# A change to a kernel

A Trainium2 kernel in raw Bass. Each change is traced through the code before it is run; then its result is given, and at the end why.

## The inputs

From the reference program:

~~~python
D_MODEL = 1024
BATCH = 1
SEQ = 256
DEPTH = 2
GRID_W = 64
Q_BLOCK = 128
HEAD_DIM = 64
ROPE_THETA = 10000.0
EPS = 1e-6
NEG_INF = -1e30
A_HEADS = 8
A_KV_HEADS = 2
B_HEADS = 8
B_BRANCHES = ((128, 1), (512, 4), (2048, 16))
NUM_BUCKETS = 32
REL_MAX_DISTANCE = 1024
C_HEADS = 16
C_Q_RANK = 256
C_KV_RANK = 128
C_NOPE_DIM = 64
C_ROPE_DIM = 32
C_V_DIM = 64
D_FF = 4 * D_MODEL
A_Q_W = A_HEADS * HEAD_DIM
A_KV_W = A_KV_HEADS * HEAD_DIM
B_W = B_HEADS * HEAD_DIM
AB_IN_W = A_Q_W + 2 * A_KV_W + 3 * B_W
AB_OUT_IN = A_Q_W + B_W
C_DOWN_W = C_Q_RANK + C_KV_RANK + C_ROPE_DIM
C_QK_DIM = C_NOPE_DIM + C_ROPE_DIM
C_OUT_IN = C_HEADS * C_V_DIM
N_EVEN = (DEPTH + 1) // 2
N_ODD = DEPTH // 2
N_EVEN_2 = (DEPTH + 1) // 2
N_ODD_2 = DEPTH // 2
MIX_WIDTH = D_MODEL
HALF = MIX_WIDTH // 2
ML_HEADS = 4
ML_HD = HALF // ML_HEADS
ML_CHUNK = 64
FOX_HEADS = 8
FOX_HD = HALF // FOX_HEADS
FOX_QBLOCK = 128
SSM_HEADDIM = 64
SSM_HEADS = HALF // SSM_HEADDIM
SSM_GROUPS = 2
SSM_CONV = 4
def setup_inputs(seed=0):
    out = dict(first_inputs(seed))
    for name, value in second_inputs(seed + 1).items():
        if name != "x":
            out[name + "_2"] = value
    return out
def setup_inputs(seed=0):
    import zlib
    import numpy as np
    out = dict(_drawn_inputs(seed))
    spreads = {}
    factors = {'norm_mix_g': 7.033,
     'a_q_norm_g': 8.0,
     'a_k_norm_g': 8.0,
     'c_q_norm_g': 8.0,
     'c_kv_norm_g': 8.0,
     'ev_ml_norm_2': 8.0,
     'od_conv_b_2': 8.0,
     'od_d_skip_2': 8.0,
     'od_ssm_norm_2': 8.0,
     'od_pool_b_2': 8.0,
     'od_pool_scale_2': 3.003,
     'ffn_conv_b_2': 6.512}
    for name, (base, spread) in spreads.items():
        noise = np.random.default_rng([zlib.crc32(name.encode()), seed]).standard_normal(out[name].shape)
        drawn = base * np.exp(spread * noise) if base else spread * noise
        out[name] = __import__('jax').numpy.asarray(drawn.astype(out[name].dtype))
    for name, factor in factors.items():
        out[name] = (out[name] * factor).astype(out[name].dtype)
    return out
~~~

## The kernel

This version passes the check below. Parts that the changes do not touch are left out, as marked.

~~~python
import math
from contextlib import ExitStack
import numpy as np
import concourse.bass as bass
import concourse.mybir as mybir
F32 = mybir.dt.float32
F32R = mybir.dt.float32r
ACT = mybir.ActivationFunctionType
ALU = mybir.AluOpType
AX = mybir.AxisListType
P = 128
T = 256
TT = T // P
# ... lines 14 to 19 left out
RMS_EPS, LN_EPS = 1e-6, 1e-5
ALPHA = 4.0 ** 0.25
RAW, CUT = 3, 4
AHEAD = 3
CW = 2048
# ... lines 25 to 31 stand in the diff
START, _n = {}, 0
for _name, _k in STREAM:
    START[_name] = _n
    _n += _k
CHUNKS = _n
PARTS = [("mix_g", 16), ("mlp_g", 16), ("final_g", 8), ("aq_g", 1), ("aq_gs", 1), ("ak_g", 1), ("ak_gs", 1),
# ... lines 38 to 45 left out
NPAR = _n
# ... lines 47 to 53 left out
def build(nc, x, stream, params, consts, onehot, logc, relb, evb_row, ln_rows, pool_w, pool_mat, vec_row, vec_scratch, out):
    with ExitStack() as ctx:
# ... lines 56 to 58 left out
        def S(name):
            if name not in sems:
                sems[name] = ctx.enter_context(nc.semaphore(name))
            return sems[name]
        bank = [ctx.enter_context(nc.psum_tensor(f"bank{b}", [P, 512], F32)) for b in range(8)]
        raw = sb("raw", [P, RAW, CW])
        w_hi = sb("w_hi", [P, CUT, 8, 256], F32R)
        w_lo = sb("w_lo", [P, CUT, 8, 256], F32R)
        xs = sb("xs", [P, DT, 2, T], F32R)
        xs_hi, xs_lo = xs[:, :, 0, :], xs[:, :, 1, :]
        h = sb("h", [P, DT, T])
        par = sb("par", [P, NPAR])
# ... lines 71 to 75 left out
        tb = sb("tb", [P, 2, 512])
# ... lines 77 to 92 left out
        sq = carve(2048, "p (k t) -> p k t", t=T)
        yb = carve(2048, "p (k t) -> p k t", t=T)
        prob = carve(1024, "p (b n) -> p b n", b=2)
        probT = carve(1024, "p (b n) -> p b n", b=2)
        prob3 = [prob[:, 0, :], prob[:, 1, :], tb[:, 0, :]]
        prob4 = [prob[:, 0, :], prob[:, 1, :], tb[:, 0, :], tb[:, 1, :]]
        r_q, eps_col = small[:, 24:40], small[:, 16:18]
        mixer = used[0]
        qa = carve(1536, "p (k t) -> p k t", t=T)
        qb = carve(2048, "p (k t) -> p k t", t=T)
# ... lines 103 to 109 stand in the diff
        vc = carve(2048, "p (s n) -> p s n", s=TT)
        used[0] = mixer
        ef = carve(5120, "p (k t) -> p k t", t=T)
        ve = carve(2048, "p (s n) -> p s n", s=TT)
        evb = yb.rearrange("p k t -> p (k t)")[:, 0:1024]
# ... lines 115 to 138 left out
        r_bc, eps_s, r_col = rstd[:, :], mu[:, :], small[:, 60:62]
# ... lines 140 to 152 left out
        def pc(name, i=0, rows=P):
            return par[0:rows, COL[name] + i:COL[name] + i + 1]
        def cc(name, n, rows=P):
            return con[0:rows, CC[name]:CC[name] + n]
        eye, ones = cc("eye", 128), cc("ones", 128)
        def over(ap, n, where=1):
            if where == 1:
                return ap.unsqueeze(1).to_broadcast([ap.shape[0], n, ap.shape[1]])
            return ap.unsqueeze(2).to_broadcast([ap.shape[0], ap.shape[1], n])
# ... lines 162 to 170 left out
        fills = [0] * 8
# ... lines 172 to 174 left out
        made = {}
        def claim(pe, key):
            while turn[0] % 8 >= rotating[0]:
                turn[0] += 1
            b = turn[0] % 8
            turn[0] += 1
            return claim_bank(pe, key, b)
        def claim_bank(pe, key, b):
            if fills[b]:
                pe.wait_ge(S(f"bank{b}_drained"), fills[b])
# ... lines 185 to 188 left out
        def filled(ins, key):
            b = made[key][0]
            fcount[b] += 1
            ins.then_inc(S(f"bank{b}_filled"), 1)
            made[key][2:] = [f"bank{b}_filled", fcount[b]]
        def filled_by_chunk(key, c):
            made[key][2:] = ["chunk_used", c + 1]
        def full(eng, key):
            b, _, s, n = made[key]
            eng.wait_ge(S(s), n)
            return bank[b]
        def drained(ins, key):
            return ins.then_inc(S(f"bank{made[key][0]}_drained"), 1)
# ... lines 202 to 207 stand in the diff
            mm = nc.tensor.matmul
            def chunk(c):
                pe.wait_ge(S("w_lo_ready"), c + 1)
                return w_hi[:, c % CUT], w_lo[:, c % CUT]
            def used_up(ins):
                ins.then_inc(S("chunk_used"), 1)
            def three(out, lh, ll, rh, rl, start, stop):
                mm(out, lh, rh, start=start, stop=False, skip_group_check=True)
                mm(out, lh, rl, start=False, stop=False, skip_group_check=True)
                return mm(out, ll, rh, start=False, stop=stop, skip_group_check=True)
            def dense(name, rows, first=0, tiles=2, wait=None, pairs=False, tiles_in=tuple(range(8)), between=lambda i: None,
                      after=lambda i: None, src=(xs_hi, xs_lo)):
                for i in range(first, rows):
                    c = START[name] + i
                    hi, lo = chunk(c)
                    o = claim(pe, (name, i))
                    nt = tiles if i == rows - 1 else 2
                    stepwise = i == 0 and wait is not None
                    order = [(j, k) for k in tiles_in for j in range(nt)] if stepwise else \
                        [(j, k) for j in range(nt) for k in range(8)]
                    for j, k in order:
                        if not stepwise and (j, k) == (1, 0):
                            between(i)
                        if stepwise and pairs and j == 0 and k % 2 == 0:
                            pe.wait_ge(S("xs_ready"), XS[wait] - 3 + tiles_in.index(k) // 2)
                        if stepwise and not pairs and j == 0:
                            pe.wait_ge(S("xs_ready"), XS[wait] - 7 + tiles_in.index(k))
                        s = slice(j * P, (j + 1) * P)
                        last = three(o[:, j * T:(j + 1) * T], hi[:, k, s], lo[:, k, s], src[0][:, k, :],
                                     src[1][:, k, :], start=(k == tiles_in[0] and not j) if stepwise else k == 0, stop=(k == 7))
                    used_up(last)
                    filled_by_chunk((name, i), c)
                    after(i)
            def dense_beside(name, rows, first=0, wait=None, tiles_in=tuple(range(8))):
                for i in range(first, rows):
                    c = START[name] + i
                    hi, lo = chunk(c)
                    o = [claim(pe, (name, i)), claim(pe, (name, i, "second"))]
                    stepwise = i == 0 and wait is not None
                    order = [(j, k) for k in tiles_in for j in range(2)] if stepwise else [(j, k) for j in range(2) for k in range(8)]
                    for j, k in order:
                        if stepwise and j == 0 and k % 2 == 0:
                            pe.wait_ge(S("xs_ready"), XS[wait] - 3 + tiles_in.index(k) // 2)
                        s = slice(j * P, (j + 1) * P)
                        mm(o[j][:, :], hi[:, k, s], xs[:, k, :, :].rearrange("p a t -> p (a t)"), start=(k == tiles_in[0]), stop=False,
                           skip_group_check=True)
# ... lines 254 to 259 left out
            def half_piece(name, part, j, src):
                c = START[name] + 2 * part + j // 4
                hi, lo = half_views(c)
                key = (name, part, j // 2)
# ... lines 264 to 275 left out
            def last_half(name, i, src, wait, sums=lambda: None):
                c = START[name] + 2
                hi, lo = half_views(c)
# ... lines 279 to 287 left out
                hi, lo = half_views(c + 1)
# ... lines 289 to 314 left out
            def down_by_tokens(name, kt, ready, i):
                chunks, o = 2 * kt // 4, {}
                for c in range(chunks):
                    hi, lo = half_views(START[name] + c)
                    steps = [(u, t) for u in range(4) for t in range(TT)] if c < chunks - 1 else \
                        [(u, t) for t in range(TT) for u in range(4)]
                    for u, t in steps:
                        n, k = divmod(4 * c + u, kt)
                        key = (name, 2 * n + t)
# ... lines 324 to 334 left out
            def token_major(name, blocks, wait):
                for n in range(blocks):
                    o = [claim(pe, (name, n, t)) for t in range(TT)]
                    for kb in range(2):
                        c = START[name] + 2 * n + kb
                        hi, lo = chunk(c)
                        hi = hi.rearrange("p a b -> p (a b)").rearrange("p (k n) -> p k n", k=4)
                        lo = lo.rearrange("p a b -> p (a b)").rearrange("p (k n) -> p k n", k=4)
# ... lines 343 to 350 left out
            def down(name, kt, ready, per, after):
                for c in range(kt * 4 // 8):
                    hi, lo = chunk(START[name] + c)
                    for u in range(8 * c, 8 * c + 8):
                        n, k = divmod(u, kt)
                        if n == 0 and k % per == 0:
                            pe.wait_ge(S("hidden_ready"), ready + k // per + 1)
# ... lines 358 to 369 left out
            def token_sums(i):
                o = claim(pe, ("ssq", i))
                pe.wait_ge(S("squares_summed"), i + 1)
                for j in range(2):
                    last = mm(o[:, 0:T], ones, squares[:, j * T:(j + 1) * T], start=(j == 0), stop=(j == 1))
                if i in (0, 2, 4):
                    for t in range(TT):
                        for j in range(2):
                            last = mm(o[:, T + t:T + t + 1], squares[:, j * T + t * P:j * T + (t + 1) * P], ones[:, 0:1],
                                      start=(j == 0), stop=(j == 1))
                filled(last, ("ssq", i))
            def project(name, wait):
                dense(name, 4, wait=wait, src=(xo_hi, xo_lo))
# ... lines 383 to 425 stand in the diff
                o = claim(pe, ("vb", n)) if t == 0 else bank[made[("vb", n)][0]]
                s = slice(t * P, (t + 1) * P)
                for k in range(8):
                    last = three(o[:, t * T:(t + 1) * T], xs_hi[:, k, s], xs_lo[:, k, s], hi[:, k, :], lo[:, k, :],
                                 start=(k == 0), stop=(k == 7))
# ... lines 431 to 437 stand in the diff
            def b_tile(n, j):
                c = START["b_qk"] + n if n < 3 else START["b_qk3"]
                hi, lo = chunk(c)
                o = claim(pe, ("b_qk", n)) if j == 0 else bank[made[("b_qk", n)][0]]
                s = slice(j * P, (j + 1) * P)
                for k in range(8):
                    last = three(o[:, j * T:(j + 1) * T], hi[:, k, s], lo[:, k, s], xs_hi[:, k, :], xs_lo[:, k, :],
# ... lines 445 to 448 left out
            def first_half(name, m, wait):
                c = START[name] + m // 2
                hi, lo = (x.rearrange("p a b -> p (a b)").rearrange("p (j k n) -> p j k n", j=4, k=4) for x in chunk(c))
                if m == 0:
                    pe.wait_ge(S("xs_ready"), XS[wait] - 4)
# ... lines 454 to 464 left out
            def second_half(name, k, wait, tiles):
                c = START[name] + 2 + (k - 4) // 2
                hi, lo = (x.rearrange("p a b -> p (a b)").rearrange("p (k j n) -> p k j n", k=2, j=8) for x in chunk(c))
                pe.wait_ge(S("xs_ready"), XS[wait] - 7 + k)
# ... lines 469 to 481 left out
            def pair_scores(name, p, q, k, gate=None):
                o = [claim(pe, (name, "S", 2 * p + e)) for e in range(2)]
                last = [None, None]
                for t in range(TT):
                    for e in range(2):
                        i = 2 * p + e
                        last[e] = mm(o[e][:, t * T:(t + 1) * T], q(i)[:, t * P:(t + 1) * P], k(i), start=gate is None or t == 0,
                                     stop=gate is None, skip_group_check=gate is not None)
                if gate:
                    for t in range(TT):
                        for e in range(2):
                            row, rows = gate(2 * p + e)
                            last[e] = mm(o[e][:, t * T:(t + 1) * T], row, rows, start=False, stop=(t == 1), skip_group_check=True)
                for e in range(2):
                    filled(last[e], (name, "S", 2 * p + e))
# ... lines 497 to 505 left out
            def pair_values(name, p, base, v, probT=probT):
                for e in range(2):
                    evacuated(pe, (name, "T", 2 * p + e))
                o = claim(pe, (name, "O", p))
                for s in range(TT):
                    for e in range(2):
                        last = mm(o[64 * e:64 * e + 64, 0:T], v(2 * p + e, s), probT[:, e, s * T:(s + 1) * T],
                                  start=(s == 0), stop=(s == 1))
                last.then_inc(S("pair_pv"), 1)
                made[(name, "O", p)][2:] = ["pair_pv", base // 2 + p + 1]
            def ab_step(p):
                if p < 4:
                    pe.wait_ge(S("qa_ready"), p // 2 + 1)
                    pe.wait_ge(S("ka_ready"), 1)
# ... lines 520 to 526 stand in the diff
                    b_tile(0, 0)
                elif p < 4:
                    b_tile(p - 1, 1)
                elif p == 4:
                    v_tile(1, 1)
# ... lines 532 to 549 left out
                elif p == 8:
                    second_half("ab_out", 6, "ab", range(4))
                if p == 1:
                    evacuated(pe, "va")
                elif p in (5, 7):
                    evacuated(pe, ("vb", (p - 5) // 2))
# ... lines 556 to 562 stand in the diff
                    second_half("ab_out", 7, "ab", range(8))
            for p in range(9):
                ab_step(p)
            def opened(name, wait, banks, sums):
                for i in range(4):
# ... lines 568 to 570 left out
                    hi, lo = (x.rearrange("p a b -> p (a b)").rearrange("p (k j n) -> p k j n", k=2, j=8) for x in chunk(c))
                    pe.wait_ge(S("xs_ready"), XS[wait] - 3 + i)
# ... lines 573 to 588 left out
            dense("c_down", 3, tiles=1, wait="n2", pairs=True, between=lambda c: token_sums(2) if c == 1 else None)
# ... lines 590 to 599 left out
            def uq(n):
                c = START[f"c_uq{n // 4}"]
                hi, lo = (x.rearrange("p a b -> p (a b)").rearrange("p (k n) -> p k n", k=2) for x in chunk(c))
# ... lines 603 to 613 left out
            def kn(n):
                hi, lo = (x.rearrange("p a b -> p (a b)") for x in chunk(START["c_ukv"]))
# ... lines 616 to 621 left out
            def c_values(n):
                c = START["c_ukv"]
                hi, lo = (x.rearrange("p a b -> p (a b)") for x in chunk(c))
# ... lines 625 to 894 left out
        def _(act):
            af = nc.scalar.activation
            chain = [0]
            def link(ins):
                chain[0] += 1
                ins.then_inc(S("act_chain"), 1)
                act.wait_ge(S("act_chain"), chain[0])
            def cut(c):
                if c >= CHUNKS:
                    return
                act.wait_ge(S(f"raw{c % RAW}"), 16 * (c // RAW + 1))
                if c >= CUT:
                    act.wait_ge(S("chunk_used"), c - CUT + 1)
                af(w_hi[:, c % CUT].rearrange("p a b -> p (a b)"), raw[:, c % RAW, :], ACT.Copy)\
                    .then_inc(S("w_hi_ready"), 1)
# ... lines 910 to 918 left out
            def high_pair(n, src, g):
                for j in range(2):
                    ins = af(xs_hi[:, 2 * n + j, :], src[:, j * T:(j + 1) * T], ACT.Copy,
                             scale=pc(g[0], g[1] + 2 * n + j))
                ins.then_inc(S("xs_hi"), 1)
            def square_pair(n, src):
                af(sums[:, :] if n == 0 else squares, src, ACT.Square).then_inc(S("pair_squared"), 1)
# ... lines 926 to 965 left out
            def norm(i):
                g, b, p0 = ln_par(i)
                for t in range(TT):
# ... lines 969 to 974 left out
                    if i == 8:
                        key = last_piece(i, 0, t)
                        drained(af(token_half(0, t), by_tile(bank[made[key][0]][:, :]), ACT.Identity, **factor), key)
                        continue
                    key = last_piece(i, 1, t)
                    o = bank[made[key][0]]
                    for n in PAIRS if t == 0 else (0, 1):
                        src = token_pair(n, t) if n < 2 else by_tile(o[:, (n - 2) * T:(n - 1) * T])
# ... lines 983 to 987 left out
                def affine(n):
                    o = full(act, ("turn", i, n))
                    for j in range(2):
                        k = 2 * n + j
                        af(o[:, j * T:(j + 1) * T], o[:, j * T:(j + 1) * T], ACT.Identity, bias=pc(b, p0 + k),
                           scale=pc(g, p0 + k)).then_inc(S("affine_act"), 1)
# ... lines 994 to 1006 left out
            def mlp(name, opened=False):
                hb = HT[name]
                def high(i):
                    act.wait_ge(S("squared"), SQ[name] + i + 1)
                    af(hT_hi[:, 2 * i:2 * i + 2, :].rearrange("p a b -> p (a b)"), bank[made[(name, i)][0]][:, :],
                       ACT.Copy).then_inc(S("hidden_hi"), 1)
                for i in range(17):
                    if i >= 1:
                        high(i - 1)
                    if i < 16:
# ... lines 1017 to 1019 left out
                        if opened and i < 6:
# ... lines 1021 to 1023 left out
                            af(tb[:, i % 2, :], o[:, :], ACT.Relu).then_inc(S("relu"), 1)
                        else:
                            evacuated(act, (name, i, "second"))
                            af(o[:, :], tb[:, i % 2, :], ACT.Relu).then_inc(S("relu"), 1)
# ... lines 1028 to 1030 left out
            def gated(name, layer):
                def first(i):
# ... lines 1033 to 1035 left out
                    for j in range(2):
                        t = 22 * j + i
                        af(gate[i % 2][:, j * T:(j + 1) * T], tb[:, i % 2, j * T:(j + 1) * T], ACT.Identity,
                           bias=pc("fcb", 44 * layer + t), scale=pc("fcw", 132 * layer + 88 + t)).then_inc(S("tap2"), 1)
# ... lines 1040 to 1042 left out
                for i in range(23):
# ... lines 1044 to 1046 left out
                    if i >= 1:
# ... lines 1048 to 1050 left out
                        af(hT_hi[:, a, :], gate[a % 2][:, 0:T], ACT.Copy).then_inc(S("hidden_hi"), 1)
# ... lines 1052 to 1057 left out
                        load_rows(n)
            def chunks(name, n):
                for i in range(n):
                    cut(START[name] + i + AHEAD)
# ... lines 1062 to 1098 stand in the diff
            warm(ACT.Exp)
            act.wait_ge(S("vec_stored"), 16)
            for t in range(TT):
                for a in range(4):
                    src = bass.AP(vec_scratch.tensor, 255 - P * t - 32 * a, [[511, 32], [512 * 32, 8], [1, T]])
                    act.dma_start(biasB[32 * a:32 * a + 32, :, t, :], src).then_inc(S("bias_loaded"), 16)
            def v_copies(n):
# ... lines 1106 to 1108 left out
                drained(ins, ("vb", n))
# ... lines 1110 to 1114 left out
                    pair_exps("AB", p, 0, lambda i, t: r_q[:, 2 * i + t:2 * i + t + 1])
                elif p < 8:
                    pair_exps("AB", p, 0)
# ... lines 1118 to 1140 left out
            for n, g in enumerate([("cq_g", 0), ("ckv_g", 0)]):
# ... lines 1142 to 1144 left out
                ins.then_inc(S("xs_hi"), 1)
                act.wait_ge(S("xs_ready"), XS["cq"] - 1 + n)
                drained(af(c_sq[:, 2 * n:2 + n, :].rearrange("p a b -> p (a b)"), o[:, 0:(2 - n) * T], ACT.Square),
# ... lines 1148 to 1339 left out
        def _(dve):
            v = nc.vector
            chain = [0]
            def link(ins):
                chain[0] += 1
                ins.then_inc(S("dve_chain"), 1)
                dve.wait_ge(S("dve_chain"), chain[0])
            xh = [0]
            def rest(dst, src, hi):
                xh[0] += 1
                dve.wait_ge(S("xs_hi"), xh[0])
                return v.tensor_tensor(dst, src, hi.bitcast(F32), ALU.subtract)
            def low_pair(n, src, g):
                xh[0] += 1
                dve.wait_ge(S("xs_hi"), xh[0])
                for j in range(2):
                    k = 2 * n + j
                    ins = v.scalar_tensor_tensor(xs_lo[:, k, :], src[:, j * T:(j + 1) * T], pc(g[0], g[1] + k),
                                                 xs_hi[:, k, :].bitcast(F32), ALU.mult, ALU.subtract)
                ins.then_inc(S("xs_ready"), 1)
# ... lines 1360 to 1397 left out
            def norm(i, factor=None):
                def piece(n, t):
# ... lines 1400 to 1415 left out
                    at = 12 * t + 6 * n
# ... lines 1417 to 1451 left out
                key = last_piece(i, 1, 1)
# ... lines 1453 to 1483 left out
            def fold(name, i):
                for j, key in enumerate([(name, i), (name, i, "second")]):
                    o = full(dve, key)
                    ins = v.tensor_reduce(tb[:, i % 2, j * T:(j + 1) * T], o[:, :].rearrange("p (a t) -> p t a", a=2), AX.X, ALU.add)
                    if j or name in HT2:
                        drained(ins, key)
            def mlp(name, norm_of):
                hb = HT[name]
                def low(i):
# ... lines 1493 to 1498 left out
                    v.engine_nop().then_inc(S("hidden_ready"), 1)
                for i in range(17):
# ... lines 1501 to 1504 left out
                    if i < 16:
                        dve.wait_ge(S("relu"), SQ[name] + i + 1)
                        o = bank[made[(name, i)][0]]
                        v.tensor_tensor(o[:, :], tb[:, i % 2, :], o[:, :], ALU.mult).then_inc(S("squared"), 1)
                    if i == 2:
                        inverse_square(norm_of)
            def gated(name, layer):
                hb, tp = HT[name], TAP[name]
                for i in range(23):
# ... lines 1514 to 1527 left out
                    if i < 22:
# ... lines 1529 to 1531 left out
                        for tap in (1, 2):
                            for j in range(2):
                                ti = 22 * j + i
                                ins = v.scalar_tensor_tensor(t[:, j, tap:T], u[:, j, 0:T - tap],
                                                             pc("fcw", 132 * layer + 44 * (2 - tap) + ti),
                                                             t[:, j, tap:T], ALU.mult, ALU.add)
                                if (tap, j) == (2, 1):
                                    ins.then_inc(S("tapped"), 1)
                                else:
                                    link(ins)
            def hb2(name):
# ... lines 1543 to 1560 stand in the diff
            dve.wait_ge(S("rooted"), 1)
# ... lines 1562 to 1605 stand in the diff
                for i in (2 * p, 2 * p + 1):
                    b = base + i
                    o = full(dve, (name, "S", i))
                    nm = small[:, 2 * (b % 4):2 * (b % 4) + 2]
# ... lines 1610 to 1617 left out
            def pair_probs(name, p, base):
                for i in (2 * p, 2 * p + 1):
# ... lines 1620 to 1625 left out
                    v.tensor_tensor(pr, pr, over(rc, T, 2), ALU.mult).then_inc(S("prob_ready"), 1)
                    dve.wait_ge(S("prob_ready"), b + 1)
            def pair_low(name, p, dst, xs0):
                o = full(dve, (name, "O", p))
                drained(rest(dst[1][:, xs0 + p, :], o[:, 0:T], dst[0][:, xs0 + p, :]), (name, "O", p))
                evacuated(dve, (name, "O", p))
                v.engine_nop().then_inc(S("xs_ready"), 1)
# ... lines 1633 to 1980 left out
            for n in range(2):
                o = bank[made[("pool", n)][0]]
                xh[0] += 1
                dve.wait_ge(S("xs_hi"), xh[0])
# ... lines 1985 to 1988 left out
                v.engine_nop().then_inc(S("xs_ready"), 1)
# ... lines 1990 to 2009 left out
        def _(pool):
            def low(c, slot_r, slot_c):
                pool.wait_ge(S("w_hi_ready"), c + 1)
# ... lines 2013 to 2022 left out
            for c in range(CHUNKS // body * body, CHUNKS):
                low(c, c % RAW, c % CUT)
            evacuated(pool, last_piece(8, 0, 0))
            pool.wait_ge(S("ln_rows_loaded"), 16 * 4)
            first = token_half(0, 0)
            nc.gpsimd.tensor_tensor(first, first, ln_g[:, 0:4, :], ALU.mult).then_inc(S("first_gained"), 1)
            pool.wait_ge(S("first_gained"), 1)
# ... lines 2030 to 2039 stand in the diff
            sp.dma_start(prob.rearrange("p b n -> p (b n)")[0:8, 512:1024], logc).then_inc(S("const_loaded"), 16)
            sp.dma_start(tb[0:32, 0, 0:8], relb).then_inc(S("const_loaded"), 16)
            sp.dma_start(pw[:, :, :], pool_w).then_inc(S("const_loaded"), 16)
            body = RAW * CUT
            rounds = (CHUNKS - RAW) // body
            with nc.sync.Fori(0, rounds) as i:
                for j in range(body):
                    sp.wait_ge(S("w_lo_ready"), i * body + j + 1)
                    sp.dma_start(raw[:, j % RAW, :], stream[bass.ds(i * body + j + RAW, 1)].rearrange("a p n -> (a p) n"))\
                        .then_inc(S(f"raw{j % RAW}"), 16)
            for c in range(RAW + rounds * body, CHUNKS):
                sp.wait_ge(S("w_lo_ready"), c - RAW + 1)
                sp.dma_start(raw[:, c % RAW, :], stream[c]).then_inc(S(f"raw{c % RAW}"), 16)
            for n, t, done, count in ((1, 0, "result_dve", 1), (0, 0, "result_pool", 1), (1, 1, "result_dve", 2),
                                      (0, 1, "result_dve", 3)):
                sp.wait_ge(S(done), count)
                sp.dma_start(out[:, 4 * n:4 * n + 4, t * P:(t + 1) * P], token_half(n, t)).then_inc(S("stored"), 16)
            sp.wait_ge(S("stored"), 16 * 4)
# ... lines 2058 to 2107 left out
        full = np.where((q[:, None] <= q[None, :]) & (q[:, None] > q[None, :] - w), 1 / np.minimum(q + 1, w).astype(f)[None, :], 0)
        full = full - np.eye(T, dtype=f)
        mat[:, g, 0:T], mat[:, g, T:] = full[:P], full[P:, P:]
    return c, onehot, np.ascontiguousarray(np.broadcast_to(logc, (8, 512))), mat
def by_output(w):
    n = w.shape[1]
    return w.reshape(8, P, n // 256, 256).transpose(2, 1, 0, 3).reshape(-1, P, CW)
def by_unit(w):
    kt = w.shape[0] // P
    return w.reshape(kt, P, 4, 256).transpose(2, 0, 1, 3).reshape(-1, 8, P, 256).transpose(0, 2, 1, 3).reshape(-1, P, CW)
# ... lines 2118 to 2120 left out
def by_input_half(w):
    first = w[:512].reshape(4, P, 2, 4, P).transpose(2, 1, 3, 0, 4).reshape(2, P, CW)
    second = w[512:].reshape(2, 2, P, 8, P).transpose(0, 2, 1, 3, 4).reshape(2, P, CW)
    return np.concatenate([first, second])
def by_opened(w):
    return np.concatenate([w[:, :1024].reshape(4, 2, P, 8, P).transpose(0, 2, 1, 3, 4).reshape(4, P, CW), by_output(w[:, 1024:])])
# ... lines 2127 to 2131 left out
def padded(*parts, width):
    w = np.concatenate(parts, 1)
    return np.concatenate([w, np.zeros((w.shape[0], width - w.shape[1]), w.dtype)], 1)
def lay_out(i):
    ab = i["ab_w_in"][0]
    qa, ka, va, qb, kb, vb = np.split(ab, np.cumsum([512, 128, 128, 512, 512]), axis=1)
# ... lines 2138 to 2145 left out
    ukv = i["c_w_ukv"][0].reshape(128, 16, 128)
    ukv = np.concatenate([ukv[:, :, :64].reshape(128, 1024), ukv[:, :, 64:].reshape(128, 1024)], 1)[None]
    ev = i["ev_w_in_2"][0]
    cuts = np.cumsum([512, 512, 512, 512, 4, 4, 512, 512, 512])
    mq, mk, mv, mo, mi, mf, fq, fk, fv, ff = np.split(ev, cuts, axis=1)
    bq, bk, bv, bo, bi, bf, bfq, bfk, bfv, bff = np.split(i["ev_b_in_2"][0], cuts)
# ... lines 2152 to 2162 stand in the diff
        "gates": by_output(padded(padded(mf, ff, width=128), mi, width=256)),
        "ev_mv": by_block(mv), "ev_fv": by_block(fv), "ev_qk": by_output(np.concatenate([mq, mk], 1)),
        "ev_mo": by_output(mo), "ev_fqk": by_output(np.concatenate([x[:, P * n:P * n + P] for n in range(4) for x in (fq, fk)], 1)),
        "ev_out": by_half(i["ev_w_out_2"][0], 0), "fup0": by_output(up[0]), "fdown0": by_token_unit(i["ffn_w_down_2"][0]),
        "dt": by_output(padded(dt, width=256)), "od_xbc": by_output(xbc), "od_pool": by_block(pl), "od_z": by_output(z),
        "od_out": by_half(i["od_w_out_2"][0], 1), "fup1": by_output(up[1]), "fdown1": by_token_unit(i["ffn_w_down_2"][1]),
# ... lines 2169 to 2171 left out
    stream = np.concatenate([parts[name] for name, _ in STREAM])
    par = np.zeros((P, NPAR), np.float32)
# ... lines 2174 to 2226 left out
~~~

## The check

Each version is built for the chip and then run in the instruction-level simulator with its race detector on. The run must end, and the outputs must be finite and agree with the reference within bounds. A version can fail by a data race, a semaphore race, a deadlock, NaN or inf, wrong values, a read of memory that it has not written, or a refusal by the build. The simulator fills memory that was never written with NaN and refuses most reads of bytes that still belong to an earlier tile.

## Change 1, to the kernel above

~~~diff
--- before.py
+++ after.py
@@ -25,7 +25,7 @@
 PIECES = 4
 PAIRS = (0, 2, 1, 3)
 TILES = (0, 1, 4, 5, 2, 3, 6, 7)
-STREAM = [("ab_k", 1), ("ab_q", 2), ("va", 1), ("vb", 1), ("b_qk", 3), ("vb1", 1), ("b_qk3", 1), ("ab_out", 4), ("up0", 16), ("down0", 16),
+STREAM = [("ab_kv", 1), ("ab_q", 2), ("vb", 1), ("b_qk", 3), ("vb1", 1), ("b_qk3", 1), ("ab_out", 4), ("up0", 16), ("down0", 16),
           ("c_down", 3), ("c_uq0", 1), ("c_ukv", 1), ("c_uq1", 1), ("c_out", 4), ("up1", 16), ("down1", 16),
           ("gates", 1), ("ev_mv", 2), ("ev_qk", 4), ("ev_mo", 2), ("ev_fv", 2), ("ev_fqk", 4), ("ev_out", 4), ("fup0", 22), ("fdown0", 11),
           ("dt", 1), ("od_xbc", 4), ("od_pool", 2), ("od_z", 2), ("od_out", 4), ("fup1", 22), ("fdown1", 11)]
@@ -103,7 +103,7 @@
         v0 = carve(1280, "p (s n) -> p s n", s=TT)
         biasB = carve(4096, "p (h t k) -> p h t k", h=8, t=TT)
         lg = carve(1024, "p (b n) -> p b n", b=2)
-        k_std = sq[:, 4:6, :]
+        raws = yb[:, 0:6, :]
         used[0] = mixer
         qc = carve(4096, "p (k t) -> p k t", t=T)
         kc = carve(4096, "p (k t) -> p k t", t=T)
@@ -202,6 +202,9 @@
         def evacuated(eng, key):
             b, n, _, _ = made[key]
             eng.wait_ge(S(f"bank{b}_drained"), n)
+        for n in range(4):
+            fills[3 + n] += 1
+            made[("x_gained", n)] = [3 + n, fills[3 + n], None, None]
         block = ctx.enter_context(nc.Block())
         @block.tensor
         def _(pe):
@@ -383,43 +386,59 @@
             def keep_gate_banks(name):
                 rotating[0] = 6
                 gate_free[name] = fills[6:8]
-            pe.wait_ge(S("base_loaded"), 32)
-            def sums_and_bias(c):
-                if c == 0:
-                    token_sums(0)
-                    pe.wait_ge(S("const_loaded"), 16 * 5)
-                    o = claim(pe, "relb")
-                    filled(mm(o[0:8, :], tb[0:32, 0, 0:8], probT.rearrange("p b n -> p (b n)")[0:32, 0:512],
-                              start=True, stop=True), "relb")
+            def high_products(c, key, first):
+                pe.wait_ge(S("w_hi_ready"), c + 1)
+                o = claim(pe, key)
+                if first:
+                    for src, ready in ((xs_hi, "xs_hi"), (xs_lo, "xs_ready")):
+                        for k in range(8):
+                            if k % 2 == 0:
+                                pe.wait_ge(S(ready), k // 2 + 1)
+                            for j in range(2):
+                                mm(o[:, j * T:(j + 1) * T], w_hi[:, c % CUT, k, j * P:(j + 1) * P], src[:, k, :],
+                                   start=(src is xs_hi and k == 0 and j == 0), stop=False, skip_group_check=True)
                 else:
-                    pe.wait_ge(S("ka_sq"), 1)
-                    o = claim(pe, "ka_ssq")
-                    filled(mm(o[:, :], cc("blk", 128), sq[:, 4:6, :].rearrange("p k t -> p (k t)"), start=True, stop=True), "ka_ssq")
-                    swapped(2)
+                    for j in range(2):
+                        for k in range(8):
+                            for src in (xs_hi, xs_lo):
+                                mm(o[:, j * T:(j + 1) * T], w_hi[:, c % CUT, k, j * P:(j + 1) * P], src[:, k, :],
+                                   start=(src is xs_hi and k == 0 and j == 0), stop=False, skip_group_check=True)
+            def low_products(c, key):
+                _, lo = chunk(c)
+                o = bank[made[key][0]]
+                for j in range(2):
+                    for k in range(8):
+                        last = mm(o[:, j * T:(j + 1) * T], lo[:, k, j * P:(j + 1) * P], xs_hi[:, k, :], start=False, stop=(k == 7),
+                                  skip_group_check=True)
+                used_up(last)
+                filled_by_chunk(key, c)
             def swapped(n):
                 o = claim(pe, ("qa_swap", n))
-                filled(mm(o[:, :], cc("perm", 128), qa[:, 2 * n:2 * n + 2, :].rearrange("p k t -> p (k t)"),
-                          start=True, stop=True), ("qa_swap", n))
-            dense("ab_k", 1, wait="n0", pairs=True)
-            dense("ab_q", 2, between=sums_and_bias)
-            hi, lo = chunk(START["va"])
+                if n == 2:
+                    filled(mm(o[:, 0:T], cc("perm", 128), raws[:, 4, :], start=True, stop=True), ("qa_swap", n))
+                else:
+                    filled(mm(o[:, :], cc("perm", 128), raws[:, 2 * n:2 * n + 2, :].rearrange("p k t -> p (k t)"),
+                              start=True, stop=True), ("qa_swap", n))
+            high_products(START["ab_kv"], ("ab_kv", 0), True)
+            low_products(START["ab_kv"], ("ab_kv", 0))
+            high_products(START["ab_q"], ("ab_q", 0), False)
+            pe.wait_ge(S("base_loaded"), 16)
+            token_sums(0)
+            pe.wait_ge(S("const_loaded"), 16 * 5)
+            o = claim(pe, "relb")
+            filled(mm(o[0:8, :], tb[0:32, 0, 0:8], probT.rearrange("p b n -> p (b n)")[0:32, 0:512], start=True, stop=True), "relb")
+            low_products(START["ab_q"], ("ab_q", 0))
+            high_products(START["ab_q"] + 1, ("ab_q", 1), False)
+            pe.wait_ge(S("ka_copied"), 1)
+            pe.wait_ge(S("ka_sq"), 1)
+            o = claim(pe, "ka_ssq")
+            filled(mm(o[:, 0:T], cc("blk", 128), sq[:, 4, :], start=True, stop=True), "ka_ssq")
+            swapped(2)
             o = claim(pe, "va")
             for t in range(TT):
-                for k in range(8):
-                    s = slice(t * P, (t + 1) * P)
-                    last = three(o[:, t * P:(t + 1) * P], xs_hi[:, k, s], xs_lo[:, k, s], hi[:, k, 0:P], lo[:, k, 0:P],
-                                 start=(k == 0), stop=(k == 7))
-            used_up(last)
-            filled_by_chunk("va", START["va"])
-            pe.wait_ge(S("qa_sq"), 1)
-            swapped(0)
-            swapped(1)
-            o = claim(pe, "qa_sums")
-            for t in range(TT):
-                for n in range(4):
-                    last = mm(o[:, 4 * n + t:4 * n + t + 3:2], sq[:, n, t * P:(t + 1) * P], cc("blk", 128)[:, 0:128:64],
-                              start=True, stop=True)
-            filled(last, "qa_sums")
+                last = nc.tensor.transpose(o[:, t * P:(t + 1) * P], raws[:, 5, t * P:(t + 1) * P], eye)
+            filled(last, "va")
+            low_products(START["ab_q"] + 1, ("ab_q", 1))
             def v_tile(n, t):
                 c = START[("vb", "vb1")[n]]
                 hi, lo = chunk(c)
@@ -431,7 +450,18 @@
                 if t == 1:
                     used_up(last)
                     filled_by_chunk(("vb", n), c)
+            pe.wait_ge(S("qa_copied"), 1)
+            swapped(0)
             v_tile(0, 0)
+            pe.wait_ge(S("qa_copied"), 2)
+            swapped(1)
+            pe.wait_ge(S("qa_sq"), 2)
+            o = claim(pe, "qa_sums")
+            for t in range(TT):
+                for n in range(4):
+                    last = mm(o[:, 4 * n + t:4 * n + t + 3:2], sq[:, n, t * P:(t + 1) * P], cc("blk", 128)[:, 0:128:64],
+                              start=True, stop=True)
+            filled(last, "qa_sums")
             v_tile(0, 1)
             def half(ap, i):
                 return ap[64 * (i % 2):64 * (i % 2) + 64]
@@ -520,7 +550,7 @@
                 elif p < 8:
                     evacuated(pe, ("b_qk", p - 4))
                 if p < 4:
-                    pair_scores("AB", p, lambda i: half(qa, i)[:, i // 2, :], lambda i: half(qa, i)[:, 4 + i // 4, :])
+                    pair_scores("AB", p, lambda i: half(qa, i)[:, i // 2, :], lambda i: half(qa, i)[:, 4, :])
                 elif p < 8:
                     pair_scores("AB", p, lambda i: half(qb, i)[:, i // 2 - 4, :], lambda i: half(qb, i)[:, i // 2, :])
                 if p == 0:
@@ -556,7 +586,7 @@
                 if p == 8:
                     turn[0] += 4
                 if p >= 1:
-                    pair_values("AB", p - 1, 0, (lambda i, s: v0[:, s, 64 * (i // 4):64 * (i // 4) + 64]) if p <= 4 else
+                    pair_values("AB", p - 1, 0, (lambda i, s: v0[:, s, 64 * (i % 2):64 * (i % 2) + 64]) if p <= 4 else
                                 (lambda i, s: v0[:, s, 64 * i - 384:64 * i - 320]))
                 if p == 8:
                     second_half("ab_out", 6, "ab", range(4, 8))
@@ -1062,37 +1092,40 @@
             def pair_of_h(n):
                 return h[:, 2 * n:2 * n + 2, :].rearrange("p a b -> p (a b)")
             cut(0)
-            act.wait_ge(S("x_loaded"), 16)
-            act.wait_ge(S("base_loaded"), 32)
+            act.wait_ge(S("par_loaded"), 16)
             for n in range(4):
+                act.wait_ge(S(f"x{n // 2}_loaded"), 16)
                 high_pair(n, pair_of_h(n), ("mix_g", 0))
+            square_pair(0, pair_of_h(0))
+            square_pair(1, pair_of_h(1))
             cut(1)
-            for n in range(4):
-                if n >= 2:
-                    act.wait_ge(S("squares_free"), n - 1)
-                square_pair(n, pair_of_h(n))
+            act.wait_ge(S("squares_free"), 1)
+            square_pair(2, pair_of_h(2))
             cut(2)
+            act.wait_ge(S("squares_free"), 2)
+            square_pair(3, pair_of_h(3))
             warm(ACT.Sqrt)
             act.wait_ge(S("const_loaded"), 16 * 5)
-            for n, (table, g) in enumerate([("cosA", "aq_g"), ("sinA", "aq_gs"), ("cosA", "ak_g"), ("sinA", "ak_gs")]):
-                ins = af(lg[:, n // 2, n % 2 * T:(n % 2 + 1) * T], cc(table, T), ACT.Copy, scale=pc(g))
+            for n, (table, g) in enumerate([("cosA", "ak_g"), ("sinA", "ak_gs"), ("cosA", "aq_g"), ("sinA", "aq_gs")]):
+                at = (n + 2) % 4
+                ins = af(lg[:, at // 2, at % 2 * T:(at % 2 + 1) * T], cc(table, T), ACT.Copy, scale=pc(g))
             ins.then_inc(S("tables"), 1)
-            cut(START["ab_k"] + AHEAD)
             act.wait_ge(S("ka_copied"), 1)
-            af(sq[:, 4:6, :], qa[:, 4:6, :], ACT.Square).then_inc(S("ka_sq"), 1)
+            af(sq[:, 4, :], raws[:, 4, :], ACT.Square).then_inc(S("ka_sq"), 1)
             root_of_sums(0)
-            cut(START["ab_q"] + AHEAD)
+            cut(START["ab_kv"] + AHEAD)
             evacuated(act, "relb")
             act.dma_start(vec_row, prob.rearrange("p b n -> p (b n)")[0:8, 0:512]).then_inc(S("row_stored"), 16)
-            cut(START["ab_q"] + 1 + AHEAD)
             act.wait_ge(S("ka_mean"), 1)
             o = bank[made["ka_ssq"][0]]
-            drained(af(k_std.rearrange("p a b -> p (a b)"), o[:, :], ACT.Sqrt), "ka_ssq")
-            act.wait_ge(S("qa_copied"), 1)
-            af(sq[:, 0:4, :], qa[:, 0:4, :], ACT.Square).then_inc(S("qa_sq"), 1)
+            af(o[:, 0:T], o[:, 0:T], ACT.Sqrt).then_inc(S("k_rooted"), 1)
+            cut(START["ab_q"] + AHEAD)
+            for n in range(2):
+                act.wait_ge(S("qa_copied"), n + 1)
+                af(sq[:, 2 * n:2 * n + 2, :], raws[:, 2 * n:2 * n + 2, :], ACT.Square).then_inc(S("qa_sq"), 1)
+            cut(START["ab_q"] + 1 + AHEAD)
             act.wait_ge(S("row_stored"), 16)
             act.dma_start(vec_scratch, vec_row.unsqueeze(1).to_broadcast([8, 32, 512])).then_inc(S("vec_stored"), 16)
-            chunks("va", 1)
             cut(START["vb"] + AHEAD)
             act.wait_ge(S("r_mean"), 1)
             af(r_q, r_q, ACT.Sqrt, scale=64.0).then_inc(S("r_rooted"), 1)
@@ -1543,18 +1576,30 @@
                 return HT2[name]
             dve.wait_ge(S("base_loaded"), 32)
             link(v.memset(small[:, :], 0.0))
+            dve.wait_ge(S("par_loaded"), 16)
             for n in range(4):
-                low_pair(n, h[:, 2 * n:2 * n + 2, :].rearrange("p a b -> p (a b)"), ("mix_g", 0))
+                dve.wait_ge(S(f"x{n // 2}_loaded"), 16)
+                o = bank[made[("x_gained", n)][0]]
+                for j in range(2):
+                    ins = v.tensor_scalar(o[:, j * T:(j + 1) * T], h[:, 2 * n + j, :], pc("mix_g", 2 * n + j), None, ALU.mult)
+                ins.then_inc(S("x_scaled"), 1)
+                dve.wait_ge(S("x_scaled"), n + 1)
+                rest(xs_lo[:, 2 * n:2 * n + 2, :], o[:, :].rearrange("p (a b) -> p a b", a=2),
+                     xs_hi[:, 2 * n:2 * n + 2, :]).then_inc(S("xs_ready"), 1)
+                dve.wait_ge(S("xs_ready"), n + 1)
+                drained(v.engine_nop(), ("x_gained", n))
             for n in range(1, 4):
                 add_squares(0, n)
                 if n < 3:
                     v.engine_nop().then_inc(S("squares_free"), 1)
             def pair_of(n, ap=qa):
                 return ap[:, 2 * n:2 * n + 2, :]
-            o = full(dve, ("ab_k", 0))
-            drained(v.tensor_copy(pair_of(2).rearrange("p a b -> p (a b)"), o[:, :]), ("ab_k", 0))
-            evacuated(dve, ("ab_k", 0))
-            v.engine_nop().then_inc(S("ka_copied"), 1)
+            ka = qa[:, 4, :]
+            tabs = [lg[:, 0, 0:T], lg[:, 0, T:2 * T], lg[:, 1, 0:T], lg[:, 1, T:2 * T]]
+            o = full(dve, ("ab_kv", 0))
+            v.tensor_copy(raws[:, 4:6, :].rearrange("p a b -> p (a b)"), o[:, :]).then_inc(S("ka_copied"), 1)
+            dve.wait_ge(S("tables"), 1)
+            drained(v.tensor_tensor(ka, o[:, 0:T], tabs[2], ALU.mult), ("ab_kv", 0))
             o = full(dve, "relb")
             drained(v.tensor_tensor(prob.rearrange("p b n -> p (b n)")[0:8, 0:512], o[0:8, :],
                                     prob.rearrange("p b n -> p (b n)")[0:8, 512:1024], ALU.add), "relb")
@@ -1562,44 +1607,44 @@
             o = full(dve, ("ssq", 0))
             link(v.tensor_scalar(eps_col, o[:, T:T + 2], RMS_EPS / D, RMS_EPS ** 2, ALU.mult, ALU.add))
             inverse_root(0)
-            o = full(dve, ("ab_q", 0))
-            drained(v.tensor_copy(pair_of(0).rearrange("p a b -> p (a b)"), o[:, :]), ("ab_q", 0))
-            tabs = [lg[:, 0, 0:T], lg[:, 0, T:2 * T], lg[:, 1, 0:T], lg[:, 1, T:2 * T]]
-            dve.wait_ge(S("tables"), 1)
-            def rope(n, c, s):
+            def cosine(n):
+                o = full(dve, ("ab_q", n))
+                v.tensor_copy(pair_of(n, raws).rearrange("p a b -> p (a b)"), o[:, :]).then_inc(S("qa_copied"), 1)
+                drained(v.tensor_tensor(pair_of(n), o[:, :].rearrange("p (a b) -> p a b", a=2), over(tabs[0], 2), ALU.mult), ("ab_q", n))
+            def sine(n):
                 o = full(dve, ("qa_swap", n))
                 o = o[:, :].rearrange("p (a b) -> p a b", a=2)
-                link(v.tensor_tensor(o, o, over(s, 2), ALU.mult))
-                link(v.tensor_tensor(pair_of(n), pair_of(n), over(c, 2), ALU.mult))
-                return drained(v.tensor_tensor(pair_of(n), pair_of(n), o, ALU.add), ("qa_swap", n))
+                link(v.tensor_tensor(o, o, over(tabs[1], 2), ALU.mult))
+                evacuated(dve, ("ab_q", n))
+                drained(v.tensor_tensor(pair_of(n), pair_of(n), o, ALU.add), ("qa_swap", n))
+                evacuated(dve, ("qa_swap", n))
+                v.engine_nop().then_inc(S("qa_ready"), 1)
+            cosine(0)
             o = full(dve, "ka_ssq")
-            o = o[:, :].rearrange("p (j t) -> p j t", j=2)
-            v.scalar_tensor_tensor(o, o, 1.0 / 64, over(eps_s, 2), ALU.mult, ALU.add).then_inc(S("ka_mean"), 1)
-            rope(2, tabs[2], tabs[3])
-            o = full(dve, ("ab_q", 1))
-            drained(v.tensor_copy(pair_of(1).rearrange("p a b -> p (a b)"), o[:, :]), ("ab_q", 1))
-            for i in range(2):
-                evacuated(dve, ("ab_q", i))
-            v.engine_nop().then_inc(S("qa_copied"), 1)
-            evacuated(dve, "ka_ssq")
-            link(v.reciprocal(k_std, k_std))
-            evacuated(dve, ("qa_swap", 2))
-            v.tensor_tensor(pair_of(2), pair_of(2), k_std, ALU.mult).then_inc(S("ka_ready"), 1)
+            v.scalar_tensor_tensor(o[:, 0:T], o[:, 0:T], 1.0 / 64, eps_s, ALU.mult, ALU.add).then_inc(S("ka_mean"), 1)
+            o = full(dve, ("qa_swap", 2))
+            link(v.tensor_tensor(o[:, 0:T], o[:, 0:T], tabs[3], ALU.mult))
+            evacuated(dve, ("ab_kv", 0))
+            drained(v.tensor_tensor(ka, ka, o[:, 0:T], ALU.add), ("qa_swap", 2))
             o = full(dve, "va")
             for t in range(TT):
                 ins = v.tensor_scalar(v0[:, t, 0:P], o[:, t * P:(t + 1) * P], r_col[:, t:t + 1], None, ALU.mult)
             drained(ins, "va")
-            rope(0, tabs[0], tabs[1])
-            evacuated(dve, ("qa_swap", 0))
-            v.engine_nop().then_inc(S("qa_ready"), 1)
+            o = bank[made["ka_ssq"][0]]
+            dve.wait_ge(S("k_rooted"), 1)
+            link(v.reciprocal(o[:, 0:T], o[:, 0:T]))
+            evacuated(dve, ("qa_swap", 2))
+            drained(v.tensor_tensor(ka, ka, o[:, 0:T], ALU.mult), "ka_ssq")
+            evacuated(dve, "ka_ssq")
+            v.engine_nop().then_inc(S("ka_ready"), 1)
+            cosine(1)
+            sine(0)
             o = full(dve, "qa_sums")
             drained(v.scalar_tensor_tensor(r_q.rearrange("p (i t) -> p i t", t=2), o[:, 0:16].rearrange("p (i t) -> p i t", t=2),
                                            1.0 / 64, over(eps_col, 8), ALU.mult, ALU.add), "qa_sums")
             evacuated(dve, "qa_sums")
             v.engine_nop().then_inc(S("r_mean"), 1)
-            rope(1, tabs[0], tabs[1])
-            evacuated(dve, ("qa_swap", 1))
-            v.engine_nop().then_inc(S("qa_ready"), 1)
+            sine(1)
             dve.wait_ge(S("r_rooted"), 1)
             link(v.reciprocal(r_q, r_q))
             def pair_maxima(name, p, base, bias, factor=None):
@@ -2030,10 +2075,12 @@
             nc.gpsimd.tensor_tensor(first, first, ln_b[:, 0:4, :], ALU.add).then_inc(S("result_pool"), 1)
         @block.sync
         def _(sp):
-            sp.dma_start(h[:, :, :], x).then_inc(S("x_loaded"), 16)
+            sp.dma_start(raw[:, 0, :], stream[0]).then_inc(S("raw0"), 16)
+            sp.dma_start(par[:, :], params).then_inc(S("par_loaded"), 16)
+            for n in range(2):
+                sp.dma_start(h[:, 4 * n:4 * n + 4, :], x[:, 4 * n:4 * n + 4, :]).then_inc(S(f"x{n}_loaded"), 16)
             sp.dma_start(con[:, 0:256], consts[:, 0:256]).then_inc(S("base_loaded"), 16)
-            sp.dma_start(par[:, :], params).then_inc(S("base_loaded"), 16)
-            for c in range(RAW):
+            for c in range(1, RAW):
                 sp.dma_start(raw[:, c, :], stream[c]).then_inc(S(f"raw{c}"), 16)
             sp.dma_start(con[:, 256:NCON], consts[:, 256:NCON]).then_inc(S("const_loaded"), 16)
             sp.dma_start(probT.rearrange("p b n -> p (b n)")[0:32, 0:512], onehot).then_inc(S("const_loaded"), 16)
@@ -2152,11 +2199,13 @@
     od = i["od_w_in_2"][0]
     z, xbc, dt, pl = np.split(od, np.cumsum([512, 1024, 8]), axis=1)
     up = i["ffn_w_up_2"].reshape(2, 1024, 2, 22, P).transpose(0, 1, 3, 2, 4).reshape(2, 1024, 5632)
+    heads = np.arange(512).reshape(2, 4, 64).transpose(1, 0, 2).reshape(-1)
+    ab_out = np.concatenate([i["ab_w_out"][0][:512][heads], i["ab_w_out"][0][512:]])
     b_qk = by_output(np.concatenate([x[:, P * n:P * n + P] for n in range(4) for x in (qb, kb)], 1))
     parts = {
-        "ab_k": by_output(np.concatenate([ka[:, :64], ka[:, :64], ka[:, 64:], ka[:, 64:]], 1)), "ab_q": by_output(qa),
-        "b_qk": b_qk[:3], "b_qk3": b_qk[3:], "vb": by_output(vb)[:1], "vb1": by_output(vb)[1:], "va": by_output(padded(va, width=256)),
-        "ab_out": by_input_half(i["ab_w_out"][0]), "up0": by_opened(i["mlp_w1"][0]), "down0": by_unit(i["mlp_w2"][0]),
+        "ab_kv": by_output(np.concatenate([ka, va], 1)), "ab_q": by_output(qa[:, heads]),
+        "b_qk": b_qk[:3], "b_qk3": b_qk[3:], "vb": by_output(vb)[:1], "vb1": by_output(vb)[1:],
+        "ab_out": by_input_half(ab_out), "up0": by_opened(i["mlp_w1"][0]), "down0": by_unit(i["mlp_w2"][0]),
         "c_down": by_output(padded(cd[:, :384], kr, kr, kr, kr, *[kr[:, swap]] * 4, width=768)),
         "c_uq0": uq[0:1], "c_ukv": ukv, "c_uq1": uq[1:2], "c_out": by_input_half(i["c_w_out"][0]), "up1": by_opened(i["mlp_w1"][1]),
         "down1": by_unit(i["mlp_w2"][1]),
~~~

### Trace

1. Hunks in the diff's order.
- `STREAM`: `ab_k`, `va` become one chunk `ab_kv`; the order is now ab_kv 0, ab_q 1-2, vb 3, b_qk 4-6.
- Carve: `k_std` is dropped; `raws = yb[:, 0:6, :]` is added.
- Before the blocks: `fills[3..6]` go up by one for `("x_gained", n)`, with no filled semaphore.
- PE prologue: `high_products`, `low_products`, swaps from `raws`, a transpose for `va`, new waits `ka_copied`, `qa_copied`, `qa_sq`; `base_loaded` is now awaited at 16.
- PE after `v_tile`: swaps 0 and 1 and `qa_sums` move here.
- `pair_scores` and `pair_values`: key tile 4 for every head, value column by `i % 2`.
- ACT prologue: waits on `par_loaded`, `x0_loaded`, `x1_loaded`; reordered cuts, squares and tables; a root in PSUM.
- DVE prologue: the gained x goes through banks 3-6, then `cosine`, `sine` and the key path.
- SP: chunk 0 first, `par` on `par_loaded`, x in halves, `con` alone on `base_loaded`.
- Host: `heads` permutation, `ab_kv` packing, permuted `ab_out`.

2. Stream counts. Before: 46 + 42 + 52 + 46 = 186 chunks; after: 185. `rounds` is (185 - 3) // 12 = 15, and (186 - 3) // 12 was 15 as well; the tail runs from 183 to 184. SP starts `stream[0]` on `raw0`, then `range(1, RAW)` fills slots 1 and 2, so each raw semaphore still gets 16 from its first chunk. The ACT cuts come as 0, 1, 2, then 0+3=3, 1+3=4, 2+3=5, and `START["vb"] + AHEAD` = 6. No chunk is skipped.

3. Host layout. `heads` becomes blocks 0, 4, 1, 5, 2, 6, 3, 7. Position i has kv head i % 2, which fits `half(qa, i)[:, 4, :]` (partitions 64*(i%2)) and `v0[:, s, 64 * (i % 2):...]`. The output rows `[:512][heads]` take the same order. `ka, va` is 128 + 128 = 256 columns, one `by_output` chunk, with k in columns 0-127 (j=0) and v in 128-255 (j=1). The weights are consistent.

4. Bank claims. `x_gained` n takes bank 3+n with made count 1. A first claim of banks 3-6 has `fills[b]` = 1, so `pe.wait_ge(S("bank3_drained"), 1)` holds PE until DVE's `drained(v.engine_nop(), ("x_gained", n))`. Does anything make that nop late with respect to the reads? `dve.wait_ge(S("xs_ready"), n + 1)` stands before it and follows `rest(...)`, so the read of the bank has completed. The operands are legal too: `rest` reads one PSUM tensor and one SBUF tensor.

5. PE's first chunk. `high_products(0, ..., True)` waits `w_hi_ready` 1, then `xs_hi` 1..4, then `xs_ready` 1..4. ACT gives `xs_hi` once per `high_pair`; DVE gives `xs_ready` once per n. PE therefore depends on DVE's first loop.

6. ACT's first waits. `par_loaded` 16 comes from the `par` DMA; `x0_loaded` and `x1_loaded` 16 each come from their own DMA. Four high pairs run, then squares 0 and 1, `cut(1)`, and `act.wait_ge(S("squares_free"), 1)`. That increment comes from DVE after `add_squares(0, 1)`. ACT also depends on DVE here.

7. Loads against waits for `base_loaded`. Old SP code had two increments of 16: `con[:, 0:256]` and `par[:, :]`. The new SP code has
`sp.dma_start(con[:, 0:256], consts[:, 0:256]).then_inc(S("base_loaded"), 16)`
and
`sp.dma_start(par[:, :], params).then_inc(S("par_loaded"), 16)`.
So `base_loaded` ends at 16. Who waits on it? PE: `pe.wait_ge(S("base_loaded"), 16)`, which fits. ACT: its old wait for 32 is removed. DVE: the context line `dve.wait_ge(S("base_loaded"), 32)` stands unchanged before `link(v.memset(small[:, :], 0.0))`, followed by the added `dve.wait_ge(S("par_loaded"), 16)`.

8. Could 32 be reached another way? The SP prologue is printed in full around these loads, and the ACT prologue's printed DMAs go to `bias_loaded`, `row_stored` and `vec_stored`. In the passing version the three waits for 32 matched exactly the two printed loads. Could a left-out line add 16 more? A third early increment there would have let the old waits at 32 pass without one of the loads, and none is printed; the shown lines give 16. DVE thus stops before its first computation.

9. Consequence by engine.
- DVE: stays at 16 < 32, so neither `xs_ready` nor `squares_free` is ever raised.
- ACT: gets through the four high pairs, two squares and `cut(1)`, then stops at `squares_free` 1.
- PE: does the `xs_hi` half of chunk 0 in its claimed bank, then stops at `xs_ready` 1.
- SP: goes on until `w_lo_ready` stops rising, since later cuts never come.

10. Can another failure come earlier among what does run? ACT reads `h`, `par` and raw slots, each after its own load's full 16, and writes `xs_hi`, `sums`, `squares`, `w_hi`. PE reads `w_hi` after `w_hi_ready` and `xs_hi` tile pairs after their count. The DMAs into `prob`, `probT` and `tb` meet no running reader. No race is visible in that prefix.

11. Remaining places, briefly. The transpose reads `raws[:, 5]` in SBUF after `ka_copied` 1 and writes fp32 PSUM, which is legal. `raws` lies on `yb`; its other printed use, `evb`, belongs to a later layer. The ACT root in `ka_ssq` follows `ka_mean`, and DVE's reciprocal follows `k_rooted`. Table slots: n=0,1 go to at=2,3 (keys) and n=2,3 to 0,1 (queries), matching `tabs`. Nothing here gives a build refusal, and none of it is reached.

12. Weighing. The unmet count at the head of the DVE queue is certain on every schedule and lies before any later arithmetic. The Trainium skill's page on debugging hangs names unsatisfiable semaphore waits as a usual cause at kernel level, and this is one. The forecast is a hang: DVE waits for `base_loaded` 32 while only 16 is ever given.

Verdict before the run: it deadlocks (chance of passing: 3 in 100).

### Result

The version deadlocked.

~~~text
DeadlockException: Deadlock detected!
simulate(): machine quiescent with 57 timeline(s) still parked — deadlock:
  core 0 I-10241: parked on SemWait { wait: SyncWait { sync_type: semaphore, id: 105, ant_name: Some("base_loaded"), wait_mode: sem_ge_imm, wait_value: Some(32), wait_reg: None }, receive_overhead_ns: 7 }
  core 0 I-12897: parked on SemWait { wait: SyncWait { sync_type: semaphore, id: 100, ant_name: Some("w_hi_ready"), wait_mode: sem_ge_reg, wait_value: None, wait_reg: Some("Pool_tmp_12894") }, receive_overhead_ns: 35 }
  core 0 I-13152: parked on SemWait { wait: SyncWait { sync_type: semaphore, id: 103, ant_name: Some("w_lo_ready"), wait_mode: sem_ge_reg, wait_value: None, wait_reg: Some("SP_tmp_13020") }, receive_overhead_ns: 0 }
  core 0 I-74: parked on SemWait { wait: SyncWait { sync_type: semaphore, id: 102, ant_name: Some("xs_ready"), wait_mode: sem_ge_imm, wait_value: Some(1), wait_reg: None }, receive_overhead_ns: 29 }
[cut]
~~~

## Trying a fix

Step 7 found this fault. The message's first line, I-10241 waiting for `base_loaded` at 32, is the unchanged DVE wait; the SP line moved to `par_loaded` set it off. The parked `xs_ready` 1 follows. The list is cut. The wait must count the one load left.

~~~diff
--- before.py
+++ after.py
@@ -1575,5 +1575,5 @@
             def hb2(name):
                 return HT2[name]
-            dve.wait_ge(S("base_loaded"), 32)
+            dve.wait_ge(S("base_loaded"), 16)
             link(v.memset(small[:, :], 0.0))
             dve.wait_ge(S("par_loaded"), 16)
~~~

The only printed `base_loaded` increment is 16, from the `con` load, so DVE now starts; `par` and both halves of `h` keep their own waits behind it. The prologue, never reached before, is the risk: the counts of banks 3 to 6, the new order of claims and the `raws` handover. Recounted, those waits close without a cycle, and the packing of the heads agrees. Left-out lines keep some doubt, but a pass is likely. Chance of passing: 87 in 100.

The patched version passed the check.

The run confirms the lowered wait and shows no second fault; the patched version was not run on a chip. The hang is cured, but no printed DVE line before `tables` needs `con`, so the memset and the gained products need not wait for it: "must count" is too strong. I-10241 is the first parked line, not "the message's first line". "Never reached before" is too wide: DVE had run none of its prologue, but ACT and PE had begun theirs.

## Why change 1 failed

A wait for at least a count can pass only if the increments that can come before it add up to at least that count. The message bears this out. Before the change, `con[:, 0:256]` and `par[:, :]` both raised `base_loaded`, 2 × 16 = 32, which met DVE's wait; after it only `con[:, 0:256]` does. A chip would hang too: the Trainium skill's page on debugging hangs lists unsatisfiable waits among the usual causes.

The trace in hindsight. The forecast of a hang was right. Step 7 decided it, by setting the one remaining increment against DVE's unchanged wait; step 8 confirmed the total from the printed lines. The recount of step 2 agrees: 186 chunks before, 185 after, 15 rounds both times, tail 183 to 184. Step 1 lists `qa_sq` among PE's new waits; PE waited on it before, at 1, and the change moves that wait and raises it to 2.

The message settles steps 7 and 8, whose doubt was a further increment in a left-out line, and step 9 on PE. ACT's stop at `squares_free` is not in the part of the message that is shown; it follows from the code. The conclusions of steps 3, 4 and 11 agree with the simulator's pass of the patched version; their behaviour on a chip was not tested.

To carry over. When an increment is removed from a semaphore or moved to another one, recount the old semaphore's total and compare it with every engine's wait on it, unchanged context lines included.
